# A change to a kernel

A Trainium2 kernel in Tile. Each change is traced through the code before it is run; then its result is given, and at the end why.

## The inputs

From the reference program:

~~~python
D_MODEL = 1024
BATCH = 1
SEQ = 1024
DEPTH = 2
GRID_W = 64
ROPE_THETA = 10000.0
EPS = 1e-6
HEAD_DIM = 64
BLOCK = 128
WINDOW = 128
A_HEADS = 6
A_KV_HEADS = 2
B_HEADS = 6
B_KV_HEADS = 2
C_HEADS = 4
C_NOPE = 64
C_ROPE = 32
C_V = 64
C_Q_RANK = 192
C_KV_RANK = 128
A_W = A_HEADS * HEAD_DIM
A_KV_W = A_KV_HEADS * HEAD_DIM
B_W = B_HEADS * HEAD_DIM
B_KV_W = B_KV_HEADS * HEAD_DIM
C_W = C_HEADS * C_V
MIX_W = A_W + B_W + C_W
IN_SPLITS = (A_W, A_KV_W, A_KV_W, A_W,
             B_W, B_KV_W, B_KV_W, B_W,
             C_Q_RANK, C_KV_RANK, C_ROPE, C_W)
IN_COLS = 2656
kernel_name = "hybrid_parallel_heads_encoder"
_drawn_inputs = setup_inputs
def setup_inputs(seed: int = 0) -> dict:
    key = jax.random.key(seed)
    ks = jax.random.split(key, 13)
    f32 = jnp.float32
    def nrm(k, shape, scale):
        return jax.random.normal(k, shape, f32) * scale
    return {
        "x": nrm(ks[0], (BATCH, SEQ, D_MODEL), 1.0),
        "norm_g": 1.0 + nrm(ks[1], (DEPTH, D_MODEL), 0.02),
        "w_in": nrm(ks[2], (DEPTH, D_MODEL, IN_COLS), D_MODEL ** -0.5),
        "a_q_norm": 1.0 + nrm(ks[3], (DEPTH, HEAD_DIM), 0.02),
        "a_k_norm": 1.0 + nrm(ks[4], (DEPTH, HEAD_DIM), 0.02),
        "b_sink": nrm(ks[5], (DEPTH, B_HEADS), 0.5),
        "c_q_norm": 1.0 + nrm(ks[6], (DEPTH, C_Q_RANK), 0.02),
        "c_kv_norm": 1.0 + nrm(ks[7], (DEPTH, C_KV_RANK), 0.02),
        "c_w_uq": nrm(ks[8], (DEPTH, C_Q_RANK, C_HEADS * (C_NOPE + C_ROPE)), C_Q_RANK ** -0.5),
        "c_w_ukv": nrm(ks[9], (DEPTH, C_KV_RANK, C_HEADS * (C_NOPE + C_V)), C_KV_RANK ** -0.5),
        "w_out": nrm(ks[10], (DEPTH, MIX_W, D_MODEL), MIX_W ** -0.5),
        "final_g": 1.0 + nrm(ks[11], (D_MODEL,), 0.02),
    }
def setup_inputs(seed=0):
    import zlib
    import numpy as np
    out = dict(_drawn_inputs(seed))
    spreads = {}
    factors = {'norm_g': 8.0,
     'a_q_norm': 8.0,
     'a_k_norm': 8.0,
     'b_sink': 8.0,
     'c_q_norm': 8.0,
     'c_kv_norm': 8.0,
     'final_g': 2.829}
    for name, (base, spread) in spreads.items():
        noise = np.random.default_rng([zlib.crc32(name.encode()), seed]).standard_normal(out[name].shape)
        drawn = base * np.exp(spread * noise) if base else spread * noise
        out[name] = __import__('jax').numpy.asarray(drawn.astype(out[name].dtype))
    for name, factor in factors.items():
        out[name] = (out[name] * factor).astype(out[name].dtype)
    return out
~~~

## The kernel

This version passes the check below. Parts that the changes do not touch are left out, as marked.

~~~python
import itertools
from contextlib import ExitStack
import concourse.bass as bass
import concourse.tile as tile
from concourse import mybir
from concourse._compat import with_exitstack
F32 = mybir.dt.float32
F32R = mybir.dt.float32r
AF = mybir.ActivationFunctionType
ALU = mybir.AluOpType
AX = mybir.AxisListType
PSUM = bass.MemoryType.PSUM
DRAM = bass.MemoryType.DRAM
EPS = 1e-6
POOL_PAT = (1, 0)
PV_CHUNK = 2
WBUFS = 4
WV_ST = 2
TAIL = 2
LATE = 1
YB = 2
WST = 3
MW = 5
SPARE = 4
XTB = 1
QAB = 4
QC = 4
OBUFS = 4
GBUFS = 5
C_AT = (2, 3, 5, 6, 8, 9, 11, 13)
WARM = 3
XBUFS = 6
PV_PRIO = 0
SC_PRIO = 0
T_PRIO = 50
PBUFS = 5
SBANKS = 3
TBANKS = 4
OBANKS = 1
# ... lines 40 to 61 left out
):
    nc = tc.nc
    P = 128
    S, D = x.shape[1], x.shape[2]
    DEPTH = norm_g.shape[0]
    NS = S // P
    ND = D // P
    xin = x[0]
    xout = out[0]
    const = ctx.enter_context(tc.tile_pool(name="const", bufs=1))
    small = ctx.enter_context(tc.tile_pool(name="small", bufs=4))
    dram = ctx.enter_context(tc.tile_pool(name="dram", bufs=1, space=DRAM))
    queue_behind = [None]
    last_pow = [None]
    def after(ins, first):
        tc.add_manual_dep(
            ins,
            first.name,
            mybir.DependencyInfo(mybir.DependencyClass.NoSync, mybir.DependencyReason.DATA),
            reason="order",
        )
        return ins
    def dma(dst, src, eng=None):
        a, b = (t.bitcast(F32) if t.dtype == F32R else t for t in (dst, src))
        ins = (eng or nc.sync).dma_start(a, b)
        if queue_behind[0] is not None and eng is None:
            after(ins.ins, queue_behind[0])
        return ins.ins
    pinned = [False]
    class Engine:
        def __init__(self, eng):
            self.eng = eng
        def __getattr__(self, op):
            f = getattr(self.eng, op)
            if not pinned[0]:
                return f
            return lambda *a, **k: tc.keep_in_program_order(f(*a, **k))
    V, G, A, T = Engine(nc.vector), Engine(nc.gpsimd), Engine(nc.scalar), Engine(nc.tensor)
    ident = const.tile([P, P], F32, name="ident")
    dma(ident, c_ident)
    mhalf = const.tile([P, 8], F32, name="mhalf")
    nc.vector.memset(mhalf, -0.5)
    zero = const.tile([P, 1], F32, name="zero")
    nc.vector.memset(zero, 0.0)
    def rstd_of(ss, n, name, w):
        ms = small.tile([P, w], F32, tag=f"ms{w}", name=f"ms_{name}")
        V.tensor_scalar(ms, ss, 1.0 / n, EPS, ALU.mult, ALU.add)
        r = small.tile([P, w], F32, tag=f"rs{w}", name=f"rs_{name}")
        last_pow[0] = G.tensor_tensor(out=r, in0=ms, in1=mhalf[:, 0:w], op=ALU.pow).ins
        return r
    def mm3(ps, parts, first=True, last=True):
        for i, (a, b) in enumerate(parts):
            T.matmul(ps, lhsT=a, rhs=b, start=first and i == 0, stop=last and i == len(parts) - 1)
    x_next = [dram.tile([S, D], F32, name=f"x_{l}") for l in range(DEPTH - 1)]
    sc_c = 96.0 ** -0.5
    class Stage:
        def __init__(self, l):
            self.l = l
            self.ph = ExitStack()
            self.p1 = self.ph.enter_context(tc.tile_pool(name=f"p1_{l}", bufs=1, reuse_waits="tile"))
            self.hTh, self.hTl = [], []
            for i in range(2):
                self.hTh.append(self.p1.tile([P, ND, 512], F32R, name=f"hTh{l}_{i}"))
                self.hTl.append(self.p1.tile([P, ND, 512], F32R, name=f"hTl{l}_{i}"))
            self.wcount = 0
        def open_px(self):
            self.px_ = ExitStack()
            self.px = self.px_.enter_context(tc.tile_pool(name=f"px{self.l}", bufs=2, reuse_waits="tile"))
            self.ng = self.px.tile([P, D], F32, name=f"ng{self.l}", bufs=1)
        def power(self, st, src, junk):
            ss = small.tile([P, 1], F32, tag="ss1", name=f"ss{self.l}_{st}")
            A.activation(junk, src, AF.Square, accum_out=ss)
            return rstd_of(ss, D, f"x{self.l}_{st}", 1)
        def norm(self, st, xt, src, junk):
            r = self.power(st, src, junk)
            V.scalar_tensor_tensor(xt, src, r[:, 0:1], self.ng, ALU.mult, ALU.mult)
        def turn(self, st, xt, ps_t):
            hf, c0 = st // 4, (st % 4) * P
            for g in range(2):
                pt = ps_t(f"pt{self.l}_{st}_{g}")
                for j in range(4):
                    T.transpose(
                        pt[:, j * P : (j + 1) * P], xt[:, (g * 4 + j) * P : (g * 4 + j + 1) * P], ident
                    )
                hi = self.hTh[hf][:, g * 4 : g * 4 + 4, c0 : c0 + P]
                lo = self.hTl[hf][:, g * 4 : g * 4 + 4, c0 : c0 + P]
                ptv = pt.rearrange("p (j s) -> p j s", j=4)
                A.copy(hi, ptv)
                V.tensor_sub(lo, ptv, hi.bitcast(F32))
        def load_w(self, pieces, hi_eng=None, pool=None):
            ws = [], [], sum(w for _, w in pieces)
            for _ in self.w_steps(ws, pieces, hi_eng, pool):
                pass
            return ws
        def w_steps(self, ws, pieces, hi_eng=None, pool=None, lo_engs=(0, 0), later=False):
            his, los, n = ws
            kt = 4 if n <= 256 else 2
            for k0 in range(0, ND, kt):
                if later and 2 * k0 == ND:
                    hi_eng, lo_engs = A, (1, 0) if n <= 256 else (0, 0)
                self.wcount += 1
                nm = f"{self.l}_{self.wcount}"
                st_ = self.p1.tile([P, 1024], F32, tag="wst", name=f"wst{nm}", bufs=2)
                if pool is None:
                    hi = self.p1.tile([P, 1024], F32R, tag="wh", name=f"wh{nm}", bufs=WBUFS)
                    lo = self.p1.tile([P, 1024], F32R, tag="wl", name=f"wl{nm}", bufs=WBUFS)
                else:
                    hi = pool.tile([P, kt * n], F32R, tag="wh", name=f"wh{nm}", bufs=ND // kt)
                    lo = pool.tile([P, kt * n], F32R, tag="wl", name=f"wl{nm}", bufs=ND // kt)
                st_ = st_.rearrange("p (k c) -> p k c", k=kt)
                hi, lo = (t.rearrange("p (k c) -> p k c", k=kt) for t in (hi, lo))
                o = 0
                for c, w in pieces:
                    self.last_w = dma(
                        st_[:, :, o : o + w],
                        w_in[self.l, k0 * P : (k0 + kt) * P, c : c + w].rearrange("(k p) c -> p k c", p=P),
                    )
                    o += w
                for k in range(0, kt, kt // 2):
                    ks = slice(k, k + kt // 2)
                    f, h, r = st_[:, ks, :n], hi[:, ks, :n], lo[:, ks, :n]
                    if hi_eng is A:
                        A.copy(h, f)
                    else:
                        G.tensor_scalar(h, f, 1.0, 0.0, ALU.mult, ALU.add)
                    (V, G)[lo_engs[k > 0]].tensor_tensor(out=r, in0=f, in1=h.bitcast(F32), op=ALU.subtract)
                his += [hi[:, k, :n] for k in range(kt)]
                los += [lo[:, k, :n] for k in range(kt)]
                yield
        def load_wv(self):
            self.wv = self.load_w([(512, 128), (1536, 128)])
    stage = Stage(0)
    for l in range(DEPTH):
        x_src = xin if l == 0 else x_next[l - 1]
        last = l == DEPTH - 1
        x_dst = xout if last else x_next[l]
        d_gate = dram.tile([P, 8, S], F32, name=f"d_gate{l}")
        d_q = {g: dram.tile([NS, 2, P, 3, P], F32R, name=f"d_q{g}{l}") for g in "abc"}
        d_k = {g: dram.tile([2, P, S], F32R, name=f"d_k{g}{l}") for g in "ab"}
        d_kn = dram.tile([2, 2, P, S], F32R, name=f"d_kn{l}")
        d_k3 = dram.tile([2, 64, S], F32R, name=f"d_k3{l}")
        d_vc = dram.tile([P, NS, 4, P], F32R, name=f"d_vc{l}")
        d_o = dram.tile([P, 8, S], F32, name=f"d_o{l}")
        vp_ = ExitStack()
        vp = vp_.enter_context(tc.tile_pool(name=f"vp{l}", bufs=1, side="right", reuse_waits="tile"))
        vAB = vp.tile([P, NS, 4, P], F32R, name=f"vAB{l}")
        with stage.ph as ph:
# ... lines 209 to 211 left out
            wk = ph.enter_context(tc.tile_pool(name=f"wk{l}", bufs=2, side="right", reuse_waits="tile"))
            ps1 = ph.enter_context(tc.tile_pool(name=f"ps1_{l}", bufs=4, space=PSUM, reuse_waits="tile"))
            def ps_t(name):
                return ps1.tile([P, 512], F32, tag="T", name=name)
            def ps_o(name):
                return ps1.tile([P, 512], F32, tag="O", name=name)
            rope_b = wk.tile([P, NS, 2, 64], F32, name=f"rope_b{l}", bufs=1)
            rope_c = wk.tile([P, NS, 2, 32], F32, name=f"rope_c{l}", bufs=1)
            g_small = wk.tile([P, 448], F32, name=f"gs{l}", bufs=1)
            def gemm_sc(ws, st, name, between=None):
                his, los, n = ws
                hf, c0 = st // 4, (st % 4) * P
                ps = ps_o(name)
                for dt in range(ND):
                    if between and 2 * dt == ND:
                        between()
                    wh, wl = his[dt], los[dt]
                    h, lo = hTh[hf][:, dt, c0 : c0 + P], hTl[hf][:, dt, c0 : c0 + P]
                    mm3(ps[:, :n], [(h, wh), (h, wl), (lo, wh)], dt == 0, dt == ND - 1)
                return ps
            def v_rows(st, between=None):
                ps = gemm_sc(stage.wv, st, f"pzv{l}_{st}", between)
                pv_ = ps[:, 0:256].rearrange("p (h d) -> p h d", d=64)
                A.copy(vAB[:, st, :, 0:64], pv_)
                V.tensor_sub(vAB[:, st, :, 64:128], pv_, vAB[:, st, :, 0:64].bitcast(F32))
            if l == 0:
# ... lines 238 to 241 left out
                def load_x(st, cols=(slice(0, D),)):
                    xts[st] = stage.px.tile([P, D], F32, tag="xt", name=f"xt{l}_{st}", bufs=XBUFS)
                    for cs in cols:
                        queue_behind[0] = dma(xts[st][:, cs], x_src[st * P : (st + 1) * P, cs])
                pows = {}
                def power(st):
                    junk = stage.px.tile([P, D], F32, tag="junk", name=f"jk{l}_{st}", bufs=1)
                    pows[st] = stage.power(st, xts[st], junk)
                def scaled(st):
                    V.scalar_tensor_tensor(xts[st], xts[st], pows[st][:, 0:1], stage.ng, ALU.mult, ALU.mult)
                def first_norm():
                    xt = xts[0]
                    junk = stage.px.tile([P, D], F32, tag="junk", name=f"jk{l}_0", bufs=1)
                    ss = small.tile([P, 2], F32, tag="ss2", name=f"ss{l}_0")
                    e0 = small.tile([P, 1], F32, tag="e0", name=f"e0{l}")
                    ms = small.tile([P, 1], F32, tag="ms1", name=f"ms_x{l}_0")
                    r = small.tile([P, 1], F32, tag="rs1", name=f"rs_x{l}_0")
                    ps = [ps_t(f"png{c}") for c in range(2)]
                    for c, cs in enumerate(halves):
                        T.matmul(ps[c], lhsT=ones, rhs=gain[:, cs], start=True, stop=True)
                    for _ in range(WARM):
                        T.matmul(warm[:, 0:P], lhsT=ident, rhs=ident, start=True, stop=True)
                    V.tensor_copy(stage.ng[:, 0:512], ps[0])
                    for c, cs in enumerate(halves):
                        A.activation(junk[:, cs], xt[:, cs], AF.Square, accum_out=ss[:, c : c + 1])
                    A.copy(stage.ng[:, 512:1024], ps[1])
                    V.tensor_scalar(e0, ss[:, 0:1], 1.0 / D, EPS, ALU.mult, ALU.add)
                    V.scalar_tensor_tensor(ms, ss[:, 1:2], 1.0 / D, e0, ALU.mult, ALU.add)
                    G.tensor_tensor(out=r, in0=ms, in1=mhalf[:, 0:1], op=ALU.pow)
                    for cs in halves:
                        V.scalar_tensor_tensor(xt[:, cs], xt[:, cs], r[:, 0:1], stage.ng[:, cs], ALU.mult, ALU.mult)
                ones = stage.px.tile([1, P], F32, name="ones", bufs=1)
                gain = stage.px.tile([1, D], F32, name="gain", bufs=1)
# ... lines 275 to 282 left out
                stage.turn(0, xts[0], ps_t)
                load_x(1)
                power(1)
                scaled(1)
                next(steps)
                for st in range(2, XBUFS):
                    load_x(st)
                ws_a0 = [], [], 512
                steps = stage.w_steps(ws_a0, [(0, 512)], lo_engs=(0, 1), later=True)
                power(2)
                def second():
                    stage.turn(1, xts[1], ps_t)
                    scaled(2)
                    power(3)
                v_rows(0, second)
                for st in range(2, NS):
# ... lines 299 to 304 left out
                    if st + XBUFS - 2 < NS:
                        load_x(st + XBUFS - 2)
                    if st in (4, 6):
                        next(steps)
# ... lines 309 to 320 left out
            pa = pa_.enter_context(tc.tile_pool(name=f"pa{l}", bufs=1, side="right", reuse_waits="tile"))
            pb_ = ExitStack()
            rope_a = pa.tile([P, NS, 2, 64], F32, name=f"rope_a{l}")
# ... lines 324 to 326 left out
            def qk_out(u, g, st, nk):
                qk_split(qk_turn(u, g, st, nk), g, st, nk)
            def qk_turn(u, g, st, nk):
                pt = ps_t(f"pqk{g}{l}_{st}")
                for j in range(3 + nk):
                    T.transpose(pt[:, j * P : (j + 1) * P], u[:, j * P : (j + 1) * P], ident)
                return pt
            def qk_split(pt, g, st, nk):
                nm = f"{g}{l}_{st}"
                n = 3 + nk
                hi = wk.tile([P, 4, P], F32R, tag="qkh", name=f"qkh{nm}")
                lo = wk.tile([P, 4, P], F32R, tag="qkl", name=f"qkl{nm}")
                ptv = pt.rearrange("p (j s) -> p j s", j=4)[:, 0:n, :]
                A.copy(hi[:, 0:n, :], ptv)
                V.tensor_sub(lo[:, 0:n, :], ptv, hi[:, 0:n, :].bitcast(F32))
                for i, (t, eng) in enumerate(((hi, nc.scalar), (lo, None))):
                    dma(d_q[g][st, i], t[:, 0:3, :], eng)
                    if nk:
                        dma(d_k[g][i, :, st * P : (st + 1) * P], t[:, 3, :], eng)
            ws = load_w([(0, 512)]) if l else ws_a0
            tabs = pa.tile([P, NS, 4, 64], F32, name=f"tabs{l}")
            behind = last_pow[0]
            def order(ins):
                tc.keep_in_program_order(ins) if l == 0 else after(ins.ins, behind)
            tc.keep_in_program_order(
# ... lines 352 to 376 left out
            def flush(left):
                while len(late) > left:
                    qk_out(*late.pop(0))
            def add_halves():
                for u, t in halves:
                    V.tensor_add(u, t, u)
                halves.clear()
            pinned[0] = True
            pb = pb_.enter_context(tc.tile_pool(name=f"pb{l}", bufs=1, reuse_waits="tile"))
            ws_b = [], [], 512
            steps = stage.w_steps(ws_b, [(1024, 512)], A, pb)
            for st in range(NS):
# ... lines 389 to 392 left out
                z = wk.tile([P, 512], F32, tag="z", name=f"za{nm}", bufs=3)
                t = wk.tile([P, 512], F32, tag="t", name=f"ta{nm}", bufs=3)
                u = wk.tile([P, 512], F32, tag="u", name=f"ua{nm}", bufs=4)
                A.activation(t, ps, AF.Square, scale=0.125)
                A.copy(z, ps)
                ss = small.tile([P, 8], F32, tag="ss8", name=f"ssa{nm}")
# ... lines 399 to 429 left out
            for st in range(NS):
# ... lines 431 to 434 left out
                z = wk.tile([P, 512], F32, tag="z", name=f"zb{nm}", bufs=3)
# ... lines 436 to 439 left out
                t = wk.tile([P, 512], F32, tag="t", name=f"tb{nm}", bufs=3)
                u = wk.tile([P, 512], F32, tag="u", name=f"ub{nm}", bufs=4)
# ... lines 442 to 456 left out
            with ExitStack() as pc_:
                pc = pc_.enter_context(tc.tile_pool(name=f"pc{l}", bufs=1, side="right", reuse_waits="tile"))
                pg = ph.enter_context(tc.tile_pool(name=f"pg{l}", bufs=1, reuse_waits="tile"))
                gz = ph.enter_context(tc.tile_pool(name=f"gz{l}", bufs=2, reuse_waits="tile"))
                uqh = pc.tile([P, 384], F32R, name=f"uqh{l}")
                uql = pc.tile([P, 384], F32R, name=f"uql{l}")
                uqt = pc.tile([P, 384], F32R, name=f"uqt{l}")
                ukh = pc.tile([P, 512], F32R, name=f"ukh{l}")
                ukl = pc.tile([P, 512], F32R, name=f"ukl{l}")
                for i, parts in ((0, ((0, 0, 128),)), (1, ((0, 128, 64), (64, 128, 64)))):
                    s_ = wk.tile([P, 384], F32, tag="t", name=f"uq{l}_{i}", bufs=3)
# ... lines 468 to 479 left out
                s_ = wk.tile([P, 512], F32, tag="t", name=f"uk{l}", bufs=3)
# ... lines 481 to 487 left out
                cT = [
                    [pc.tile([P, 4, 512], F32R, tag=f"cT{i}", name=f"cT{l}_{i}_{hf}", bufs=1) for i in range(2)]
                    for hf in range(2)
                ]
                def c_latent(st):
                    nm = f"{l}_{st}"
                    ps = gemm_sc(ws, st, f"pzc{nm}")
                    cz = wk.tile([P, 512], F32, tag="z", name=f"cz{nm}", bufs=3)
                    ss = small.tile([P, 2], F32, tag="ss2", name=f"ssc{nm}")
                    jk = pc.tile([P, 192], F32, tag="jkc", name=f"jkc{nm}", bufs=2)
                    A.activation(jk, ps[:, 0:192], AF.Square, scale=192.0 ** -0.5, accum_out=ss[:, 0:1])
                    jk2 = pc.tile([P, 192], F32, tag="jkc", name=f"jkd{nm}", bufs=2)
# ... lines 500 to 517 left out
                    kr = pc.tile([P, 64], F32, tag="kr", name=f"kr{nm}", bufs=2)
# ... lines 519 to 531 left out
                def c_turn(st, cz):
                    nm = f"{l}_{st}"
                    cTh, cTl = cT[st // 4]
                    pt = ps_t(f"pct{nm}")
                    for j in range(4):
                        T.transpose(pt[:, j * P : (j + 1) * P], cz[:, j * P : (j + 1) * P], ident)
                    ptv = pt.rearrange("p (j s) -> p j s", j=4)
                    c0 = (st % 4) * P
                    A.copy(cTh[:, :, c0 : c0 + P], ptv)
                    V.tensor_sub(cTl[:, :, c0 : c0 + P], ptv, cTh[:, :, c0 : c0 + P].bitcast(F32))
                def c_project(st):
# ... lines 543 to 548 left out
                    u = wk.tile([P, 384], F32, tag="u", name=f"uc{nm}", bufs=4)
                    A.activation(u, ps[:, 0:384], AF.Copy, scale=sc_c)
                    t = wk.tile([P, 256], F32, tag="t", name=f"tc{nm}", bufs=3)
# ... lines 552 to 566 left out
                    vt = wk.tile([P, 4, P], F32R, tag="t", name=f"vt{nm}", bufs=3)
# ... lines 568 to 571 left out
                def c_keys(hf):
# ... lines 573 to 576 left out
                    for hp in range(2):
# ... lines 578 to 580 left out
                        hi = wk.tile([P, 512], F32R, tag="qkh", name=f"knh{l}_{hp}_{hf}")
                        lo = wk.tile([P, 512], F32R, tag="qkl", name=f"knl{l}_{hp}_{hf}")
# ... lines 583 to 586 left out
                def gate_units(c0, m0, w, ws):
                    his, los, _ = ws
                    for hf in range(2):
                        for m in range(w // P):
# ... lines 591 to 596 left out
                            g = gz.tile([P, 512], F32, tag="g", name=f"g{l}_{m0 + m}_{hf}")
# ... lines 598 to 620 left out
            pg2 = ph.enter_context(tc.tile_pool(name=f"pg2{l}", bufs=1, reuse_waits="tile"))
# ... lines 622 to 627 left out
        wa_ = ExitStack()
        queue_behind[0] = stage.last_w
        with ExitStack() as ph:
            ps2 = wa_.enter_context(tc.tile_pool(name=f"ps2_{l}", bufs=2, space=PSUM, reuse_waits="tile"))
            at = ph.enter_context(tc.tile_pool(name=f"at{l}", bufs=2, reuse_waits="tile"))
            cv = ph.enter_context(tc.tile_pool(name=f"cv{l}", bufs=1, reuse_waits="tile"))
            qg = ph.enter_context(tc.tile_pool(name=f"qg{l}", bufs=4, reuse_waits="tile"))
            ck = ph.enter_context(tc.tile_pool(name=f"ck{l}", bufs=1, reuse_waits="tile"))
            qc = ph.enter_context(tc.tile_pool(name=f"qc{l}", bufs=1, reuse_waits="tile"))
            pk_ = ExitStack()
            pk = pk_.enter_context(tc.tile_pool(name=f"pk{l}", bufs=1, side="right", reuse_waits="tile"))
            pq = pk_.enter_context(tc.tile_pool(name=f"pq{l}", bufs=1, side="right", reuse_waits="tile"))
            tcnt, qcnt = [0], [0]
            def ps_s(name):
                return ps2.tile([P, 512], F32, tag="S", name=name, bufs=SBANKS)
            def ps_t(name):
                return ps2.tile([P, 512], F32, tag="T", name=name, bufs=TBANKS)
            def ps_o(name):
                return ps2.tile([P, 512], F32, tag="O", name=name, bufs=OBANKS)
            def softmax_unit(half, sm, nm):
                nmx = [small.tile([P, 1], F32, tag=f"nmx{c}", name=f"nmx{nm}_{c}") for c in range(2)]
                p = at.tile([P, 1152], F32, tag="p", name=f"p{nm}", bufs=PBUFS)[:, 0:1024]
                for c in range(2):
                    ps = ps_s(f"s{nm}_{c}")
                    half(ps, c)
                    V.tensor_tensor_reduce(
                        p[:, c * 512 : (c + 1) * 512],
                        ps,
                        zero[:, 0:1].to_broadcast([P, 512]),
                        -1.0,
                        nmx[0][:, 0:1] if c else 3.0e38,
                        ALU.add,
                        ALU.min,
                        nmx[c],
                    )
                A.activation(p, p, AF.Exp, scale=-1.0, bias=nmx[1][:, 0:1], accum_out=sm)
                return p
            def transposed(p, pth, ptl, g, kts, nm, pool=True):
                for q0 in range(0, kts, 4):
# ... lines 667 to 674 left out
                    if pool and kts == NS and POOL_PAT[tcnt[0] % len(POOL_PAT)] == 1:
                        f = at.tile([P, 4, P], F32, tag="pf", name=f"pf{nm}_{q0}")
# ... lines 677 to 683 left out
            def new_pt(kts, nm):
                n = (kts + 3) // 4
                return (
                    [at.tile([P, 4, 3, P], F32R, tag="pth", name=f"pth{nm}_{i}", bufs=4) for i in range(n)],
                    [at.tile([P, 4, 3, P], F32R, tag="ptl", name=f"ptl{nm}_{i}", bufs=4) for i in range(n)],
                )
            def pv(vs, pth, ptl, ng, nm, done):
                po = ps_o(f"po{nm}")
                n = ng * P
                parts = [(v, t[j // 4][:, j % 4, 0:ng, :]) for j, v in enumerate(vs) for t in (pth, ptl)]
                for i in range(0, len(parts), PV_CHUNK):
                    mm3(po[:, 0:n], parts[i : i + PV_CHUNK], i == 0, i + PV_CHUNK >= len(parts))
                    if i + PV_CHUNK < len(parts):
                        yield
                t = at.tile([64, 384], F32, tag="ohalf", name=f"oh{nm}", bufs=2)
                A.copy(t[:, :n], po[64:128, :n])
                done(po, t)
                yield
            def qstack(g, qt, nm):
                qcnt[0] += 1
                i = qcnt[0] % QAB
                t = (pk if i in (1, 2) else pq).tile([P, 6, P], F32R, tag=f"qst{i}", name=f"qst{nm}")
                t = t.rearrange("p (m a) s -> p m a s", a=2)
                for par, i in ((0, 0), (0, 1), (1, 0), (1, 1)):
                    r0 = 64 * (par ^ i)
                    ins = dma(t[r0 : r0 + 64, :, par, :], d_q[g][qt, i, 64 * par : 64 * par + 64])
                return t, ins
            def divided(gt, sums, n, nm):
                pr = ps_t(f"pr{nm}")
                rc = small.tile([P, 3, 2], F32, tag="rc", name=f"rc{nm}")
                V.reciprocal(rc[:, 0:n, :], sums)
                wide = at.tile([P, 384], F32, tag="rw", name=f"rw{nm}", bufs=1)
# ... lines 716 to 722 left out
                rb = at.tile([P, 384], F32, tag="rb", name=f"rb{nm}")
# ... lines 724 to 726 left out
            class Gqa:
                def __init__(self, g, qt, m0):
                    self.g, self.qt, self.m0 = g, qt, m0
                    self.nm = f"{g}{l}_{qt}"
                    self.q, self.loaded = qstack(g, qt, self.nm)
                    self.sm = small.tile([P, 6], F32, tag=f"sm{g}", name=f"sm{self.nm}", bufs=3)
                    self.o = at.tile([P, 3, P], F32, tag="o", name=f"o{self.nm}", bufs=OBUFS)
                def gate(self):
                    self.gt = qg.tile([P, 3, P], F32, tag="gt", name=f"gt{self.nm}", bufs=GBUFS)
                    dma(self.gt, d_gate[:, self.m0 : self.m0 + 3, self.qt * P : (self.qt + 1) * P])
                def head(self, h):
                    return self.q[:, h // 2, h % 2, :]
                def out(self, po, t, kv):
                    tv = t.rearrange("p (g s) -> p g s", g=3)
                    pov = po[:, 0:384].rearrange("p (g s) -> p g s", g=3)
                    for js in ((0, 2), (1,)):
                        h0 = 3 * kv + js[0]
                        r0, m = (h0 % 2) * 64, h0 // 2
                        sl = slice(js[0], js[-1] + 1, 2)
                        V.tensor_add(self.o[r0 : r0 + 64, m : m + len(js), :], pov[0:64, sl, :], tv[:, sl, :])
                def divide(self):
                    divided(self.gt, self.sm.rearrange("p (m a) -> p m a", a=2), 3, self.nm)
                def finish(self):
                    G.tensor_tensor(out=self.o, in0=self.o, in1=self.gt, op=ALU.mult)
                    dma(d_o[:, self.m0 : self.m0 + 3, self.qt * P : (self.qt + 1) * P], self.o)
            def pipeline(units, spare):
                queue = []
                def fill():
                    while queue:
                        with tc.high_priority(PV_PRIO):
                            if next(queue[0], StopIteration) is not StopIteration:
                                return
                        queue.pop(0)
# ... lines 760 to 794 left out
            if True:
                ks, start = {}, {}
                for g, m0 in (("a", 0), ("b", 3)):
                    start[g] = Gqa(g, 0, m0)
                    for i in range(2):
                        t = pk.tile([P, 2, S], F32R, name=f"k{g}{i}_{l}")
# ... lines 801 to 803 left out
                sink = pk.tile([P, 6], F32, name=f"sink{l}")
                dma(sink, b_sink[l].partition_broadcast(P))
                mask = pk.tile([P, 384], F32, name=f"mask{l}")
                dma(mask, c_mask)
                class UnitA:
                    def __init__(self, a, kv, g, grp):
                        self.a, self.kv, self.g, self.grp = a, kv, g, grp
                        self.nm = f"{a.nm}_{kv}_{g}"
                    def scores(self):
                        a, kv, h = self.a, self.kv, 3 * self.kv + self.g
                        def half(ps, c):
                            cs = slice(c * 512, (c + 1) * 512)
                            mm3(ps, [(a.head(h), ks["a", 0][:, kv, cs]), (a.head(h), ks["a", 1][:, kv, cs])])
                        self.p = softmax_unit(half, a.sm[:, h : h + 1], self.nm)
                    def turn(self):
                        if self.g == 0:
                            self.grp["pt"] = new_pt(NS, self.nm)
                        return transposed(self.p, *self.grp["pt"], self.g, NS, self.nm)
                    def values(self):
                        kv = self.kv
                        if self.g < 2:
                            return iter(())
                        if kv == 1:
                            self.a.divide()
                        def done(po, t):
                            self.a.out(po, t, kv)
                            if kv == 1:
                                self.a.finish()
                        return pv([vAB[:, j, kv, :] for j in range(NS)], *self.grp["pt"], 3, self.nm, done)
                class UnitB:
                    def __init__(self, b, kv):
                        self.b, self.kv = b, kv
                        self.nm = f"{b.nm}_{kv}"
                        qt = b.qt
                        self.k0, self.k1 = max(qt - 1, 0), min(qt + 2, NS)
                        self.kts = self.k1 - self.k0
                    def scores(self):
# ... lines 841 to 843 left out
                        mx = small.tile([P, 3], F32, tag="bmx", name=f"bmx{nm}", bufs=2)
                        scs = at.tile([P, 1152], F32, tag="p", name=f"sc{nm}", bufs=PBUFS)
# ... lines 846 to 863 left out
                        nmb = small.tile([P, 3], F32, tag="bnm", name=f"bnm{nm}", bufs=2)
                        V.tensor_tensor(nmb, mx, sk, ALU.max)
                        V.tensor_scalar(nmb, nmb, -1.0, None, ALU.mult)
                        es = small.tile([P, 3], F32, tag="bes", name=f"bes{nm}", bufs=2)
# ... lines 868 to 881 left out
                    def turn(self):
                        self.pt = new_pt(self.kts, self.nm)
                        for g in range(3):
                            yield from transposed(self.scs[g], *self.pt, g, self.kts, f"{self.nm}_{g}")
                    def values(self):
                        if self.kv == 1:
                            self.b.divide()
                        def done(po, t):
                            self.b.out(po, t, self.kv)
                            if self.kv == 1:
                                self.b.finish()
                        vs = [vAB[:, self.k0 + j, 2 + self.kv, :] for j in range(self.kts)]
                        return pv(vs, *self.pt, 3, self.nm, done)
            def ab_done():
                pk_.close()
                vp_.close()
                wa_.oo = wa_.enter_context(tc.tile_pool(name=f"oo{l}", bufs=1, side="right", reuse_waits="tile"))
                wa_.wa = wa_.enter_context(tc.tile_pool(name=f"wa{l}", bufs=1, side="right", reuse_waits="tile"))
                for st in range(2):
                    out_rows(0, 6, st)
                for m in range(MW):
                    load_wo(wa_.wa, m)
                    if m == 0:
                        x_row(0)
                for st in range(2):
                    out_hl(0, 6, st)
                x_row(1)
                out_rows(6, 8, 0, 2)
                out_hl(6, 8, 0)
            orows, xrows, wo_ins = {}, {}, {}
            def out_rows(m0, m1, st, n=1):
                lo = wa_.oo.tile(
                    [P, m1 - m0, n * P], F32R, tag=f"ol{m0}", name=f"ol{l}_{st}_{m0}", bufs=1 if m0 else 2
                )
                wo_ins["o"] = dma(lo, d_o[:, m0:m1, st * P : (st + n) * P])
                for i in range(n):
                    orows[m0, st + i] = lo[:, :, i * P : (i + 1) * P]
            def out_hl(m0, m1, st):
                lo = orows[m0, st]
                h = wa_.oo.tile([P, m1 - m0, P], F32R, tag=f"oh{m0}", name=f"oh{l}_{st}_{m0}", bufs=1 if m0 else 2)
                A.copy(h, lo.bitcast(F32))
                V.tensor_sub(lo, lo.bitcast(F32), h.bitcast(F32))
                for m in range(m0, m1):
                    orows[m, st] = h[:, m - m0, :], lo[:, m - m0, :]
            def x_row(st):
                xrows[st] = wa_.wa.tile([P, D], F32, tag="y", name=f"y{l}_{st}", bufs=YB)
                dma(xrows[st], x_src[st * P : (st + 1) * P, :])
            wa_.w = {}
            def load_wo(pool, m, hi_eng=None):
                wa_.w[m] = hi, lo = [pool.tile([P, D], F32R, name=f"wo{t}{l}_{m}") for t in "hl"]
                for c in range(2):
                    cs = slice(c * 512, (c + 1) * 512)
                    st_ = wa_.wa.tile([P, 512], F32, tag="wost", name=f"wost{l}_{m}_{c}", bufs=WST)
                    wo_ins[0] = dma(st_, w_out[l, m * P : (m + 1) * P, cs])
                    if hi_eng is A:
                        A.copy(hi[:, cs], st_)
                    else:
                        G.tensor_scalar(hi[:, cs], st_, 1.0, 0.0, ALU.mult, ALU.add)
                    V.tensor_sub(lo[:, cs], st_, hi[:, cs].bitcast(F32))
            def out_part(st, c, m0, m1):
                if m0 == 0:
                    wa_.ps[st, c] = (ps_o if (2 * st + c) % 4 == 3 else ps_s)(f"pw{l}_{st}_{c}")
                cs = slice(c * 512, (c + 1) * 512)
                for m in range(m0, m1):
                    h, lo = orows[m, st]
                    wh, wl = (t[:, cs] for t in wa_.w[m])
                    mm3(wa_.ps[st, c], [(h, wh), (h, wl), (lo, wh)], m == 0, m == 7)
                    yield
            wa_.ps = {}
            class KeysC:
                def __init__(self, hp):
                    nm = f"{l}_{hp}"
                    self.hp = hp
                    self.k1 = ck.tile([P, 2, S], F32R, tag="k1", name=f"k1_{nm}")
                    self.v = cv.tile([P, NS, 2, P], F32R, tag="vC", name=f"vC{nm}")
# ... lines 957 to 964 left out
                def values(self):
                    dma(self.v, d_vc[:, :, 2 * self.hp : 2 * self.hp + 2, :])
            k2 = ck.tile([P, 2, S], F32R, name=f"k2_{l}")
            k3 = ck.tile([P, S], F32R, name=f"k3_{l}")
            class GroupC:
                def __init__(self, ks, hp, q0):
# ... lines 971 to 976 left out
                    for qt in range(q0, self.q1):
                        t = qc.tile([P, 2, 2, P], F32R, tag=f"qc{(hp * NS + qt) % QC}", name=f"qc{l}_{hp}_{qt}", bufs=1)
# ... lines 979 to 986 left out
                    self.o = at.tile([P, 384], F32, tag="o", name=f"o{self.nm}", bufs=OBUFS)
                    self.sm = small.tile([P, 2, self.nq], F32, tag=f"smc{self.nq}", name=f"sm{self.nm}")
                def gate(self):
                    self.gt = qg.tile([P, 384], F32, tag="gt", name=f"gt{self.nm}", bufs=GBUFS)
                    dma(self.gt[:, 0 : self.n], d_gate[:, 6 + self.hp, self.q0 * P : self.q1 * P])
                def divide(self):
                    divided(self.gt[:, 0 : self.n], self.sm.rearrange("p a g -> p g a"), self.nq, self.nm)
                def finish(self):
                    gt, o = self.gt[:, 0 : self.n], self.o[:, 0 : self.n]
                    G.tensor_tensor(out=o, in0=o, in1=gt, op=ALU.mult)
                    dma(d_o[:, 6 + self.hp, self.q0 * P : self.q1 * P], o)
            class UnitC:
                def __init__(self, c, par, g, grp):
                    self.c, self.par, self.g, self.grp = c, par, g, grp
                    self.tail = c.hp == 1 and 2 - par + 2 * (c.q1 < NS) <= TAIL
                    self.nm = f"{c.nm}_{par}_{g}"
                def scores(self):
                    ks, par, t = self.c.ks, self.par, self.c.qts[self.g]
                    def half(ps, c):
                        cs = slice(c * 512, (c + 1) * 512)
                        stack, mixed = t[:, 0, par, :], t[:, 1, par, :]
                        mm3(ps, [(stack, ks.k1[:, par, cs]), (mixed, k2[:, par, cs]), (mixed, k3[:, cs])])
                    self.p = softmax_unit(half, self.c.sm[:, par, self.g : self.g + 1], self.nm)
                def turn(self):
                    if self.g == 0:
                        self.grp["pt"] = new_pt(NS, self.nm)
                    return transposed(self.p, *self.grp["pt"], self.g, NS, self.nm, not self.tail)
                def values(self):
                    c, par = self.c, self.par
                    if self.g != c.nq - 1:
                        return iter(())
                    if par:
                        c.divide()
                    def done(po, t):
                        n, r0 = c.n, 64 * par
                        V.tensor_add(c.o[r0 : r0 + 64, 0:n], po[0:64, 0:n], t[:, 0:n])
                        if par:
                            c.finish()
                    return pv([c.ks.v[:, j, par, :] for j in range(NS)], *self.grp["pt"], c.nq, self.nm, done)
# ... lines 1026 to 1074 left out
        with ExitStack() as ph:
            ph.enter_context(wa_)
            wb = ph.enter_context(tc.tile_pool(name=f"wb{l}", bufs=1, side="right", reuse_waits="tile"))
# ... lines 1078 to 1080 left out
            if last:
                fg = wb.tile([P, D], F32, name="fg", bufs=1)
# ... lines 1083 to 1085 left out
            for st in range(NS):
                nm = f"{l}_{st}"
                s_ = slice(st * P, (st + 1) * P)
                y = xrows[st]
                if last:
                    ss = small.tile([P, 2], F32, tag="ss2", name=f"ssf{nm}")
                for c in range(2):
                    cs = slice(c * 512, (c + 1) * 512)
                    for _ in out_part(st, c, MW if (st, c) in wa_.ps else 0, 8):
                        pass
                    ps = wa_.ps[st, c]
                    V.tensor_add(y[:, cs], ps, y[:, cs])
                    if last:
                        jk = wb.tile([P, 512], F32, tag="jk", name=f"jkf{nm}_{c}", bufs=2)
                        A.activation(jk, y[:, cs], AF.Square, accum_out=ss[:, c : c + 1])
                        if c == 0:
                            e0 = small.tile([P, 1], F32, tag="e0", name=f"e0{nm}")
                            V.tensor_scalar(e0, ss[:, 0:1], 1.0 / D, EPS, ALU.mult, ALU.add)
                            V.tensor_mul(y[:, cs], y[:, cs], fg[:, cs])
                if st < NS - 2:
                    out_rows(0, 6, st + 2)
                    out_hl(0, 6, st + 2)
                    if st % 2:
                        out_rows(6, 8, st + 1, 2)
                    queue_behind[0] = wo_ins["o"]
                if st < NS - 1:
                    out_hl(6, 8, st + 1)
                if last:
                    ms = small.tile([P, 1], F32, tag="ms1", name=f"ms_f{nm}")
                    V.scalar_tensor_tensor(ms, ss[:, 1:2], 1.0 / D, e0, ALU.mult, ALU.add)
                    r = small.tile([P, 1], F32, tag="rs1", name=f"rs_f{nm}")
                    G.tensor_tensor(out=r, in0=ms, in1=mhalf[:, 0:1], op=ALU.pow)
                    tc.keep_in_program_order(nc.vector.tensor_mul(y[:, 512:1024], y[:, 512:1024], fg[:, 512:1024]))
                    A.activation(y[:, 0:512], y[:, 0:512], AF.Copy, scale=r[:, 0:1])
                    dma(x_dst[s_, 0:512], y[:, 0:512], nc.scalar)
                    V.tensor_scalar(y[:, 512:1024], y[:, 512:1024], r[:, 0:1], None, ALU.mult)
                    dma(x_dst[s_, 512:1024], y[:, 512:1024])
                    if st < NS - 2:
# ... lines 1124 to 1126 left out
                if not last:
                    xt = stage.px.tile([P, D], F32, tag="xt", name=f"xt{l + 1}_{st}", bufs=XTB)
# ... lines 1129 to 1137 left out
_INS = [
# ... lines 1139 to 1151 left out
_OUTS = [((1, 1024, 1024), "float32")]
# ... lines 1153 to 1155 left out
    def tables(pos, dim):
        e = -np.arange(0, dim, 2, dtype=np.float32) / np.float32(dim)
        inv = (10000.0 ** e.astype(np.float64)).astype(np.float32)
        ang = (pos.astype(np.float32)[:, None] * inv[None, :]).astype(np.float64)
        c, s = np.cos(ang).astype(np.float32), np.sin(ang).astype(np.float32)
        return np.concatenate([c, c], -1), np.concatenate([-s, s], -1)
# ... lines 1162 to 1176 left out
def kernel(**inputs):
# ... lines 1178 to 1186 left out
    for name, a in named:
        arrays[name] = a
        args.append(nc.dram_tensor(name, a.shape, _mybir.dt.from_np(a.dtype), kind="ExternalInput").ap())
    for i, (shape, dtype) in enumerate(_OUTS):
        dt = _mybir.dt.from_np(_np.dtype(dtype))
        args.append(nc.dram_tensor(f"out_{i}_dram", shape, dt, kind="ExternalOutput").ap())
# ... lines 1193 to 1198 left out
~~~

## The check

Each version is built for the chip and then run in the instruction-level simulator with its race detector on. The run must end, and the outputs must be finite and agree with the reference within bounds. A version can fail by a data race, a semaphore race, a deadlock, NaN or inf, wrong values, a read of memory that it has not written, or a refusal by the build. The simulator fills memory that was never written with NaN and refuses most reads of bytes that still belong to an earlier tile. Tile gives a tile its slot at its first write; tiles of one tag take their slots in the order in which the code first writes them, while other ready work may be reordered; a deadlock over slots is found when the kernel is built.

## Change 1, to the kernel above

~~~diff
--- before.py
+++ after.py
@@ -128,12 +128,12 @@
             self.px_ = ExitStack()
             self.px = self.px_.enter_context(tc.tile_pool(name=f"px{self.l}", bufs=2, reuse_waits="tile"))
             self.ng = self.px.tile([P, D], F32, name=f"ng{self.l}", bufs=1)
-        def power(self, st, src, junk):
+        def square(self, st, src, junk):
             ss = small.tile([P, 1], F32, tag="ss1", name=f"ss{self.l}_{st}")
             A.activation(junk, src, AF.Square, accum_out=ss)
-            return rstd_of(ss, D, f"x{self.l}_{st}", 1)
+            return ss
         def norm(self, st, xt, src, junk):
-            r = self.power(st, src, junk)
+            r = rstd_of(self.square(st, src, junk), D, f"x{self.l}_{st}", 1)
             V.scalar_tensor_tensor(xt, src, r[:, 0:1], self.ng, ALU.mult, ALU.mult)
         def turn(self, st, xt, ps_t):
             hf, c0 = st // 4, (st % 4) * P
@@ -244,16 +244,18 @@
                     for cs in cols:
                         queue_behind[0] = dma(xts[st][:, cs], x_src[st * P : (st + 1) * P, cs])
                 pows = {}
-                def power(st):
+                def square(st):
                     junk = stage.px.tile([P, D], F32, tag="junk", name=f"jk{l}_{st}", bufs=1)
-                    pows[st] = stage.power(st, xts[st], junk)
+                    return stage.square(st, xts[st], junk)
+                def power(st, ss=None):
+                    pows[st] = rstd_of(square(st) if ss is None else ss, D, f"x{l}_{st}", 1)
                 def scaled(st):
                     V.scalar_tensor_tensor(xts[st], xts[st], pows[st][:, 0:1], stage.ng, ALU.mult, ALU.mult)
                 def first_norm():
                     xt = xts[0]
                     junk = stage.px.tile([P, D], F32, tag="junk", name=f"jk{l}_0", bufs=1)
                     ss = small.tile([P, 2], F32, tag="ss2", name=f"ss{l}_0")
-                    e0 = small.tile([P, 1], F32, tag="e0", name=f"e0{l}")
+                    e0 = small.tile([P, 1], F32, tag="e0", name=f"e0{l}", bufs=2)
                     ms = small.tile([P, 1], F32, tag="ms1", name=f"ms_x{l}_0")
                     r = small.tile([P, 1], F32, tag="rs1", name=f"rs_x{l}_0")
                     ps = [ps_t(f"png{c}") for c in range(2)]
@@ -280,9 +282,10 @@
                 steps = stage.w_steps(stage.wv, [(512, 128), (1536, 128)], lo_engs=(0, 1), later=True)
                 first_norm()
                 next(steps)
+                load_x(1)
+                ss = square(1)
                 stage.turn(0, xts[0], ps_t)
-                load_x(1)
-                power(1)
+                power(1, ss)
                 scaled(1)
                 next(steps)
                 for st in range(2, XBUFS):
@@ -304,7 +307,7 @@
                     v_rows(st - 1)
                     if st + XBUFS - 2 < NS:
                         load_x(st + XBUFS - 2)
-                    if st in (4, 6):
+                    if st in (6, 7):
                         next(steps)
                 v_rows(NS - 1)
                 for _ in steps:
@@ -644,6 +647,7 @@
                 return ps2.tile([P, 512], F32, tag="T", name=name, bufs=TBANKS)
             def ps_o(name):
                 return ps2.tile([P, 512], F32, tag="O", name=name, bufs=OBANKS)
+            ps_t(f"first{l}")
             def softmax_unit(half, sm, nm):
                 nmx = [small.tile([P, 1], F32, tag=f"nmx{c}", name=f"nmx{nm}_{c}") for c in range(2)]
                 p = at.tile([P, 1152], F32, tag="p", name=f"p{nm}", bufs=PBUFS)[:, 0:1024]
@@ -696,7 +700,7 @@
                     if i + PV_CHUNK < len(parts):
                         yield
                 t = at.tile([64, 384], F32, tag="ohalf", name=f"oh{nm}", bufs=2)
-                A.copy(t[:, :n], po[64:128, :n])
+                wa_.evict = A.copy(t[:, :n], po[64:128, :n]).ins
                 done(po, t)
                 yield
             def qstack(g, qt, nm):
@@ -898,16 +902,16 @@
                 wa_.oo = wa_.enter_context(tc.tile_pool(name=f"oo{l}", bufs=1, side="right", reuse_waits="tile"))
                 wa_.wa = wa_.enter_context(tc.tile_pool(name=f"wa{l}", bufs=1, side="right", reuse_waits="tile"))
                 for st in range(2):
-                    out_rows(0, 6, st)
+                    out_rows(0, MW, st)
                 for m in range(MW):
                     load_wo(wa_.wa, m)
                     if m == 0:
                         x_row(0)
                 for st in range(2):
-                    out_hl(0, 6, st)
+                    out_hl(0, MW, st)
                 x_row(1)
-                out_rows(6, 8, 0, 2)
-                out_hl(6, 8, 0)
+                out_rows(MW, 8, 0, 2)
+                out_hl(MW, 8, 0)
             orows, xrows, wo_ins = {}, {}, {}
             def out_rows(m0, m1, st, n=1):
                 lo = wa_.oo.tile(
@@ -919,8 +923,11 @@
             def out_hl(m0, m1, st):
                 lo = orows[m0, st]
                 h = wa_.oo.tile([P, m1 - m0, P], F32R, tag=f"oh{m0}", name=f"oh{l}_{st}_{m0}", bufs=1 if m0 else 2)
-                A.copy(h, lo.bitcast(F32))
-                V.tensor_sub(lo, lo.bitcast(F32), h.bitcast(F32))
+                cast = A.copy(h, lo.bitcast(F32))
+                rest = V.tensor_sub(lo, lo.bitcast(F32), h.bitcast(F32))
+                if st > 1:
+                    after(cast.ins, wa_.evict)
+                    after(rest.ins, wa_.sum)
                 for m in range(m0, m1):
                     orows[m, st] = h[:, m - m0, :], lo[:, m - m0, :]
             def x_row(st):
@@ -938,10 +945,11 @@
                     else:
                         G.tensor_scalar(hi[:, cs], st_, 1.0, 0.0, ALU.mult, ALU.add)
                     V.tensor_sub(lo[:, cs], st_, hi[:, cs].bitcast(F32))
-            def out_part(st, c, m0, m1):
+            def out_part(st, c, m0, m1, cs=None):
+                cs = cs or slice(c * 512, (c + 1) * 512)
                 if m0 == 0:
-                    wa_.ps[st, c] = (ps_o if (2 * st + c) % 4 == 3 else ps_s)(f"pw{l}_{st}_{c}")
-                cs = slice(c * 512, (c + 1) * 512)
+                    ps = (ps_o if (2 * st + c) % 4 == 3 else ps_s)(f"pw{l}_{st}_{c}")
+                    wa_.ps[st, c] = ps[:, 0 : cs.stop - cs.start]
                 for m in range(m0, m1):
                     h, lo = orows[m, st]
                     wh, wl = (t[:, cs] for t in wa_.w[m])
@@ -1019,7 +1027,7 @@
                         c.divide()
                     def done(po, t):
                         n, r0 = c.n, 64 * par
-                        V.tensor_add(c.o[r0 : r0 + 64, 0:n], po[0:64, 0:n], t[:, 0:n])
+                        wa_.sum = V.tensor_add(c.o[r0 : r0 + 64, 0:n], po[0:64, 0:n], t[:, 0:n]).ins
                         if par:
                             c.finish()
                     return pv([c.ks.v[:, j, par, :] for j in range(NS)], *self.grp["pt"], c.nq, self.nm, done)
@@ -1088,34 +1096,40 @@
                 s_ = slice(st * P, (st + 1) * P)
                 y = xrows[st]
                 if last:
-                    ss = small.tile([P, 2], F32, tag="ss2", name=f"ssf{nm}")
-                for c in range(2):
-                    cs = slice(c * 512, (c + 1) * 512)
-                    for _ in out_part(st, c, MW if (st, c) in wa_.ps else 0, 8):
+                    ss = small.tile([P, 3], F32, tag="ss3", name=f"ssf{nm}", bufs=2)
+                cuts = [0, 512, 768, 1024] if last and st == NS - 1 else [0, 512, 1024]
+                nc_ = len(cuts) - 1
+                for c in range(nc_):
+                    cs = slice(cuts[c], cuts[c + 1])
+                    for _ in out_part(st, c, MW if (st, c) in wa_.ps else 0, 8, cs):
                         pass
                     ps = wa_.ps[st, c]
                     V.tensor_add(y[:, cs], ps, y[:, cs])
                     if last:
-                        jk = wb.tile([P, 512], F32, tag="jk", name=f"jkf{nm}_{c}", bufs=2)
+                        jk = wb.tile([P, 512], F32, tag="jk", name=f"jkf{nm}_{c}", bufs=2)[:, 0 : cs.stop - cs.start]
                         A.activation(jk, y[:, cs], AF.Square, accum_out=ss[:, c : c + 1])
-                        if c == 0:
-                            e0 = small.tile([P, 1], F32, tag="e0", name=f"e0{nm}")
-                            V.tensor_scalar(e0, ss[:, 0:1], 1.0 / D, EPS, ALU.mult, ALU.add)
+                        if c < nc_ - 1:
+                            e1 = small.tile([P, 1], F32, tag=f"e{c}", name=f"e{c}{nm}", bufs=2)
+                            if c:
+                                V.scalar_tensor_tensor(e1, ss[:, c : c + 1], 1.0 / D, e0, ALU.mult, ALU.add)
+                            else:
+                                V.tensor_scalar(e1, ss[:, 0:1], 1.0 / D, EPS, ALU.mult, ALU.add)
+                            e0 = e1
                             V.tensor_mul(y[:, cs], y[:, cs], fg[:, cs])
                 if st < NS - 2:
-                    out_rows(0, 6, st + 2)
-                    out_hl(0, 6, st + 2)
+                    out_rows(0, MW, st + 2)
+                    out_hl(0, MW, st + 2)
                     if st % 2:
-                        out_rows(6, 8, st + 1, 2)
+                        out_rows(MW, 8, st + 1, 2)
                     queue_behind[0] = wo_ins["o"]
                 if st < NS - 1:
-                    out_hl(6, 8, st + 1)
+                    out_hl(MW, 8, st + 1)
                 if last:
                     ms = small.tile([P, 1], F32, tag="ms1", name=f"ms_f{nm}")
-                    V.scalar_tensor_tensor(ms, ss[:, 1:2], 1.0 / D, e0, ALU.mult, ALU.add)
+                    V.scalar_tensor_tensor(ms, ss[:, nc_ - 1 : nc_], 1.0 / D, e0, ALU.mult, ALU.add)
                     r = small.tile([P, 1], F32, tag="rs1", name=f"rs_f{nm}")
                     G.tensor_tensor(out=r, in0=ms, in1=mhalf[:, 0:1], op=ALU.pow)
-                    tc.keep_in_program_order(nc.vector.tensor_mul(y[:, 512:1024], y[:, 512:1024], fg[:, 512:1024]))
+                    tc.keep_in_program_order(nc.vector.tensor_mul(y[:, cs], y[:, cs], fg[:, cs]))
                     A.activation(y[:, 0:512], y[:, 0:512], AF.Copy, scale=r[:, 0:1])
                     dma(x_dst[s_, 0:512], y[:, 0:512], nc.scalar)
                     V.tensor_scalar(y[:, 512:1024], y[:, 512:1024], r[:, 0:1], None, ALU.mult)
~~~

### Trace

1. The hunks in order:
- `Stage.power` becomes `square`, which returns `ss` (`small`, tag `ss1`, [128,1]); `norm` calls `rstd_of` itself.
- The local `power(st, ss=None)` accepts a ready sum; `e0` in `first_norm` takes `bufs=2`.
- `load_x(1)` and `square(1)` move ahead of `stage.turn(0, ...)`; tags `xt`, `junk`, `ss1`.
- The weight steps move from trips 4, 6 to trips 6, 7; tags `wst`, `wh`, `wl`.
- `ps_t(f"first{l}")` names a PSUM tile of tag `T` that nothing writes.
- `wa_.evict` and `wa_.sum` keep instructions; `out_hl` adds manual edges for `st > 1`.
- The row split 6 | 2 becomes 5 | 3; tags `ol0`, `oh0`, `ol5`, `oh5`.
- `out_part` takes `cs`; `wa_.ps` holds a sliced tile.
- The last row is cut 512, 256, 256; tags `ss3`, `e0`, `e1`, `jk`.

2. Who writes `ss` before `power(1, ss)` reads it? `ss = square(1)` runs `A.activation(junk, src, AF.Square, accum_out=ss)`, and `rstd_of` then reads that same tile. Tag `ss1` has 4 slots, and the next tile of it comes from `power(2)`, so row 1's sum is intact. `junk` has one slot; row 0's two squares precede row 1's on ScalarE and nothing reads it. Those squares end before the slot moves on. The early square waits for `xts[1]`, whose DMA is queued behind row 0's load and needs no result of `turn(0)`. No cycle arises. In `power`, `square(st) if ss is None` keeps one-argument calls as they were.

3. Does moving the `next(steps)` trips strand a slot? For `wv`, n is 256, so kt is 4 and there are 2 steps, using 2 of the 4 `wh` slots. For `ws_a0`, n is 512, kt is 2, and there are 4 steps. The loop runs `st` from 2 to 7, so trips 6 and 7 both exist. The first two steps take slots 3 and 4. The last two need the slots of `wv`, and they are drained by `for _ in steps`, printed after `v_rows(NS - 1)`, the last reader of `wv`. Trip 2 does no step, trip 6 does the first, trip 7 the second. This is the same total of four steps, and first-write order in the tag is unchanged. The two `wst` slots turn over through the conversions, which need only their own DMA.

4. Can the never-written `ps_t` tile hold a bank? `TBANKS`, `SBANKS` and `OBANKS` add to 4 + 3 + 1 = 8 banks, the whole PSUM. A tile takes its slot at its first write, and this one has no write, so it takes none of the four. What the call can change is which tag the pool meets first, hence which banks carry `T`. The Trainium skill's PSUM page says that two engines on one bank and quadrant at once raise an error. Tile's tracked waits follow the tiles and not a fixed bank number, and `ps2` has `reuse_waits="tile"` toward the banks `ps1` held. Nothing reads the tile, so no unwritten bytes are read.

5. Are `wa_.evict` and `wa_.sum` set before use, and are the edges on one engine? `out_hl` in `ab_done` runs for st 0 and 1, and the printed `out_hl(MW, 8, st + 1)` at st = 0 is for row 1, so those skip the edges. The first printed use is `out_hl(0, MW, 2)` in trip 0 of the closing loop, traced after the C units. Their `done` sets `wa_.sum`, and `pv` sets `wa_.evict`. `cast` and `evict` are both ScalarE copies; `rest` and `sum` are both VectorE ops. The edges point to earlier-traced instructions on the same queue, so a NoSync edge needs no semaphore. The data order from `lo` to `h` to `rest` still comes from Tile. Could the edge close a cycle? That needs an eviction or sum that waits on row 2's conversion. Those wait on attention PSUM and on `ohalf`, neither written by `out_hl`, so the edges stay acyclic.

6. Does `.ins` exist when `A` is pinned? The pinned form returns `tc.keep_in_program_order(f(...))`. The existing `last_pow[0] = G.tensor_tensor(...).ins` uses the same wrapper and takes `.ins` from its result. The attribute use is therefore of the same kind.

7. Is every `orows[m, st]` filled under the 5 | 3 split? `out_hl(0, 5, st)` sets m = 0..4, and `out_hl(5, 8, st)` sets 5, 6, 7. `out_rows(5, 8, 0, 2)` sets raw `orows[5, 0]` and `orows[5, 1]`; each is replaced by a pair when its `out_hl` runs, and no call for 0..4 overwrites key 5. Trip 0: m = 5..7 of row 0 comes from `ab_done`, then row 1 is split after row 0's matmuls. Trip 1: row 1 uses it, then rows 2 and 3 load and row 2 is split. Trip 3: rows 4 and 5 load. Trip 5: rows 6 and 7 load, since 5 < 6. Trip 6 splits row 7. Trip 7 uses it and asks for nothing more.

8. Does single buffering of `ol5` and `oh5` jam? `bufs=1 if m0 else 2` gives 1. The new `ol5` at trip 1 follows the matmuls of row 1, the last reader of the old pair. The new `oh5` for row `st + 1` follows row `st`'s matmuls. The readers are all earlier in the code, so each slot comes free. Is `d_o[:, 5]` written when `out_rows(5, 8, 0, 2)` reads it? Row 5 belongs to group B (`m0` 3, rows 3 to 5), which the previous `out_rows(0, 6, st)` read earlier in `ab_done`.

9. Early `out_part` calls lie among omitted lines. The closing loop resumes at `MW if (st, c) in wa_.ps`, that is 5, so the early part covers m = 0..4, exactly what `out_hl(0, MW, ...)` supplies. Space: `ol0` and `oh0` shrink by 512 bytes × 2 slots × 2 = 2048; `ol5` grows by 1024 and `oh5` by 512, a net fall of 512 bytes. `small` trades two `e0` slots for two `ss3` and two `e1`, which is tiny growth.

10. Is the three-way cut correct? At st = 7, `cuts` is 0, 512, 768, 1024. `out_part` gives c = 0 index 14 (`S`), c = 1 index 15 (`O`), c = 2 index 16 (`S`), so 15 alone meets `% 4 == 3`. Each piece has its own bank tile, so the bit-clearing of a group's first matmul over the whole bank, which the Trainium skill's PSUM page describes, cannot reach another open group. The weight slice is 256 wide and `wa_.ps[st, c]` is sliced to 256. `cs or slice(...)` keeps a given slice, because slice objects are true.

11. Does the mean square add up? c = 0: `e0` = ss0/D + EPS. c = 1: `e1` = ss1/D + `e0`, then `e0 = e1`. After the loop `ms` = ss2/D + `e0`, with EPS once. For two pieces `nc_ - 1` is 1, as before. Gain: columns 0–512 and 512–768 are multiplied in the loop after their Square reads them; the closing multiply uses `y[:, cs]` with `cs` = 768–1024, or 512–1024 on other rows. Each column gets the gain once, then `r` once in two halves. `jk` sliced to 256 matches its input, and `ss` has columns 0..2, all written before being read on row 7.

12. Weighing: no step found a missing writer, an open cycle or a changed value. The riskiest new access is `wa_.evict` and `wa_.sum` in `out_hl` for rows 2 to 7, closed by their assignment in `pv` and `done`, traced earlier and on the same engines. Doubt remains over omitted callers of the removed `Stage.power` and the builder's treatment of the unwritten tile. The forecast is a pass.

Verdict before the run: it passes the check (chance of passing: 83 in 100).

### Result

The version passed the check. It also gave the right result on a Trainium2 chip.

## Why change 1 passed

A near version was refused by the build:

~~~text
AssertionError: In a pool, same tags must have the same bufs, align_bytes and offset, but bufs 2 != 4 or align_bytes 32 != 32 or offset None != None for e0
  line 1208, in kernel: kernel_body(tc, *args)
  line 1112, in kernel_body: e1 = small.tile([P, 1], F32, tag=f"e{c}", name=f"e{c}{nm}", bufs=2)
~~~

From that version to this one:

~~~diff
--- before.py
+++ after.py
@@ -256,5 +256,5 @@
                     junk = stage.px.tile([P, D], F32, tag="junk", name=f"jk{l}_0", bufs=1)
                     ss = small.tile([P, 2], F32, tag="ss2", name=f"ss{l}_0")
-                    e0 = small.tile([P, 1], F32, tag="e0", name=f"e0{l}")
+                    e0 = small.tile([P, 1], F32, tag="e0", name=f"e0{l}", bufs=2)
                     ms = small.tile([P, 1], F32, tag="ms1", name=f"ms_x{l}_0")
                     r = small.tile([P, 1], F32, tag="rs1", name=f"rs_x{l}_0")
~~~

The change could most easily have broken on one slot count. The closing loop now makes `small.tile([P, 1], F32, tag=f"e{c}", name=f"e{c}{nm}", bufs=2)`; at c = 0 that tag is `e0`, which `first_norm` already uses in the same pool. `small` is opened with `bufs=4`, so a tile of that tag without its own count gets 4.

The near version left `first_norm`'s tile at that default. The build stopped at the `e1` line with "same tags must have the same bufs" and "bufs 2 != 4 ... for e0". The 32 and None values in the message agree; only the count differs. The one differing line, `name=f"e0{l}", bufs=2`, makes both tiles ask for 2. The rule comes from the message.

The other new tags do not collide in the printed lines: `e1` comes only from c = 1 on the last row, and `ss3` stands apart from `ss2`, which keeps its default count.

Two slots are enough for `e0`. `first_norm` reads its tile at once into `ms`, and each closing row reads its own before the next row but one needs the slot. The sum stays right too: EPS enters once at c = 0, c = 1 adds onto it, and `ms` takes the column `nc_ - 1 : nc_`.

The trace in hindsight. No step's conclusion is found false. Step 3 is too broad where it says that the conversions "need only their own DMA": they also write `wh` and `wl` tiles, and the step itself says that the last two steps need the slots of `wv`. The outcome was reached without the risk that the near version shows. Step 1 lists "`e0` in `first_norm` takes `bufs=2`" and step 9 counts its slots, but no step asks whether the two users of tag `e0` must agree. Steps 5, 7, 10 and 11 close the real value and order risks; recounted, 14, 15 and 16 give one `O` tile, and step 9's net fall is 2048 − 1024 − 512 = 512 bytes. Step 9's early calls and part of step 3's loop rest on left-out lines; step 4's remark on bank placement is a guess. The pass settles step 12's doubts for this version: neither the unwritten `ps_t` tile nor the removal of `Stage.power` breaks it.

To carry over. When a change gives a tile an explicit `bufs`, expand a formatted tag such as `f"e{c}"` for each value and compare the count with every other tile of that tag in the same pool, the pool's default included.
